# A change to a kernel

A Trainium2 kernel in raw Bass. Each change is traced through the code before it is run; then its result is given, and at the end why.

## The inputs

From the reference program:

~~~python
D_MODEL = 1024
BATCH = 1
SEQ = 1024
DEPTH = 1
N_ATTN_HEADS = 8
ATTN_HEAD_DIM = 64
N_KV_GROUPS = 2
Q_LORA_RANK = 256
N_IDX_HEADS = 8
IDX_HEAD_DIM = 64
TOPK_MAX = 256
Q_BLOCK = 128
N_BUCKETS = 32
MAX_DISTANCE = 128
N_REC_HEADS = 4
REC_HEAD_DIM = 128
CHUNK = 64
FFN_HIDDEN = -(-8 * D_MODEL // (3 * 256)) * 256
ATTN_WIDTH = N_ATTN_HEADS * ATTN_HEAD_DIM
KV_WIDTH = N_KV_GROUPS * ATTN_HEAD_DIM
IDX_Q_WIDTH = N_IDX_HEADS * IDX_HEAD_DIM
REC_WIDTH = N_REC_HEADS * REC_HEAD_DIM
IN_SPLITS = [Q_LORA_RANK, KV_WIDTH, KV_WIDTH, IDX_HEAD_DIM, N_IDX_HEADS,
             REC_WIDTH, REC_WIDTH, REC_WIDTH, REC_WIDTH, 2 * D_MODEL]
IN_WIDTH = sum(IN_SPLITS)
IN_POINTS = [int(p) for p in np.cumsum(IN_SPLITS)[:-1]]
EPS = 1e-6
kernel_name = "hybrid_dsa_hgrn2_gated_block"
_drawn_inputs = setup_inputs
def setup_inputs(seed: int = 0) -> dict:
    key = jax.random.key(seed)
    ks = jax.random.split(key, 20)
    f32 = jnp.float32
    def w(k, shape, fan_in):
        return jax.random.normal(k, shape, f32) * (fan_in ** -0.5)
    def gain(k, shape):
        return 1.0 + 0.02 * jax.random.normal(k, shape, f32)
    return {
        "x": jax.random.normal(ks[0], (BATCH, SEQ, D_MODEL), f32),
        "c": jax.random.normal(ks[1], (BATCH, D_MODEL), f32),
        "w_ada": w(ks[2], (DEPTH, D_MODEL, 6 * D_MODEL), D_MODEL),
        "b_ada": 0.02 * jax.random.normal(ks[3], (DEPTH, 6 * D_MODEL), f32),
        "norm1_w": gain(ks[4], (DEPTH, D_MODEL)),
        "w_in": w(ks[5], (DEPTH, D_MODEL, IN_WIDTH), D_MODEL),
        "q_norm_w": gain(ks[6], (DEPTH, Q_LORA_RANK)),
        "w_uq": w(ks[7], (DEPTH, Q_LORA_RANK, ATTN_WIDTH), Q_LORA_RANK),
        "w_uq_idx": w(ks[8], (DEPTH, Q_LORA_RANK, IDX_Q_WIDTH), Q_LORA_RANK),
        "rel_bias": 0.5 * jax.random.normal(ks[9], (N_BUCKETS, N_ATTN_HEADS), f32),
        "lb_logits": 0.5 * jax.random.normal(ks[10], (DEPTH + 1, REC_WIDTH), f32),
        "rec_norm_w": gain(ks[11], (DEPTH, REC_HEAD_DIM)),
        "w_branch_attn": w(ks[12], (DEPTH, ATTN_WIDTH, D_MODEL), ATTN_WIDTH),
        "w_branch_rec": w(ks[13], (DEPTH, REC_WIDTH, D_MODEL), REC_WIDTH),
        "w_out": w(ks[14], (DEPTH, D_MODEL, D_MODEL), D_MODEL),
        "norm2_w": gain(ks[15], (DEPTH, D_MODEL)),
        "w_ffn_gate": w(ks[16], (DEPTH, D_MODEL, FFN_HIDDEN), D_MODEL),
        "w_ffn_up": w(ks[17], (DEPTH, D_MODEL, FFN_HIDDEN), D_MODEL),
        "w_ffn_down": w(ks[18], (DEPTH, FFN_HIDDEN, D_MODEL), FFN_HIDDEN),
        "final_norm_w": gain(ks[19], (D_MODEL,)),
    }
def setup_inputs(seed=0):
    import zlib
    import numpy as np
    out = dict(_drawn_inputs(seed))
    spreads = {}
    factors = {'norm1_w': 5.87,
     'q_norm_w': 8.0,
     'lb_logits': 5.801,
     'rec_norm_w': 8.0,
     'norm2_w': 15.811,
     'final_norm_w': 7.777,
     'rel_bias': 6.254}
    for name, (base, spread) in spreads.items():
        noise = np.random.default_rng([zlib.crc32(name.encode()), seed]).standard_normal(out[name].shape)
        drawn = base * np.exp(spread * noise) if base else spread * noise
        out[name] = __import__('jax').numpy.asarray(drawn.astype(out[name].dtype))
    for name, factor in factors.items():
        out[name] = (out[name] * factor).astype(out[name].dtype)
    return out
~~~

## The kernel

This version passes the check below. Parts that the changes do not touch are left out, as marked.

~~~python
import math
from contextlib import ExitStack
import numpy as np
import concourse.bass as bass
from concourse import mybir
F32 = mybir.dt.float32
F32R = mybir.dt.float32r
I32 = mybir.dt.int32
U8 = mybir.dt.uint8
ALU = mybir.AluOpType
ACT = mybir.ActivationFunctionType
AX = mybir.AxisListType
P = 128
SEQ = 1024
D = 1024
KD = D // P
NT = SEQ // P
HALF = 512
NH = 8
HD = 64
LORA = 256
# ... lines 22 to 29 left out
EPS = 1e-6
C_CQ, C_K, C_V, C_KI, C_WI = 0, 256, 384, 512, 576
C_RQ, C_RF, C_RI, C_RG, C_GATE = 584, 1096, 1608, 2120, 2632
# ... lines 33 to 36 left out
class Ring:
    def __init__(self, slots):
        self.order, self.src, self.dst, self.slot, self.full, self.free = [], {}, {}, {}, {}, {}
        self.fills, self.last = [0] * slots, [(None, None)] * slots
    def add(self, name, slot, src, dst, done, over=None):
        self.order.append(name)
        self.src[name], self.dst[name], self.slot[name] = src, dst, slot
        self.fills[slot] += len(dst) if isinstance(dst, list) else 1
        self.full[name] = 16 * self.fills[slot]
        free = {}
        for s in over or [slot]:
            now, before = self.last[s]
            if now != done:
                now, before = done, now
            self.last[s] = (now, before)
            if before:
                free[before[0].name] = max(before, free.get(before[0].name, before), key=lambda x: x[1])
        self.free[name] = list(free.values())
# ... lines 55 to 58 left out
def build(nc, ctx, T):
    def sb(name, shape, dt=F32):
        return ctx.enter_context(nc.sbuf_tensor(name, shape, dt))
    def sem(name):
        return ctx.enter_context(nc.semaphore(name))
# ... lines 64 to 69 left out
    def at(off, *dims):
        n = 1
        for d in dims:
            n *= d
        ap = arena[:, off:off + n]
        if len(dims) == 2:
            ap = ap.rearrange("p (a b) -> p a b", a=dims[0])
        if len(dims) == 3:
            ap = ap.rearrange("p (a b c) -> p a b c", a=dims[0], b=dims[1])
        return ap
    A0, B0, C0, D0, E0, F0, G0, H0 = 0, 8192, 12288, 16384, 20480, 25088, 29184, 43520
# ... lines 81 to 87 stand in the diff
    kT = [at(D0, SEQ), at(D0 + 1024, SEQ)]
    kiT = at(D0 + 2048, SEQ)
    v_tok = at(D0 + 3072, NT, P)
# ... lines 91 to 93 left out
    cqT = at(G0 + 2048, 2, SEQ)
# ... lines 95 to 98 left out
    sgT = [at(G0 + 1024 * i, SEQ) for i in range(2)]
    rqT = [at(G0 + 2048 + 1024 * i, SEQ) for i in range(2)]
    kkT = at(G0 + 4096, SEQ)
    cumT = at(G0 + 5120, SEQ)
    expT = [at(G0 + 6144 + 1024 * i, SEQ) for i in range(2)]
    zT = [at(G0 + 8192 + 1024 * i, SEQ) for i in range(2)]
    bias_rev = at(G0 + 8192, NH, 256)
# ... lines 106 to 112 stand in the diff
    o_sq = at(G0 + 4096, NT * RW)
    s_buf = [at(G0 + 4096 + 1024 * i, SEQ) for i in range(2)]
    p_buf = [at(G0 + 6144 + 1024 * i, SEQ) for i in range(2)]
# ... lines 116 to 144 left out
    ring_uq = [at(H0 + 1024 * i, 2, 512) for i in range(4)]
# ... lines 146 to 149 left out
    c_wide = sb("c_wide", [P, KD, P])
# ... lines 151 to 157 left out
    ss = sb("ss", [P, 64])
    rstd = sb("rstd", [P, 64])
# ... lines 160 to 163 left out
    lvl_mask = sb("lvl_mask", [P, 8, P], U8)
# ... lines 165 to 179 left out
    bank = [pp[i // 2][:, (i % 2) * 512:(i % 2) * 512 + 512] for i in range(8)]
# ... lines 181 to 195 left out
    mask_loaded = sem("mask_loaded")
# ... lines 197 to 208 left out
    brow_ready = sem("brow_ready")
    pj_full = sem("pj_full")
# ... lines 211 to 224 stand in the diff
    sc_added = sem("sc_added")
    sc_masked = sem("sc_masked")
# ... lines 227 to 241 left out
    ks_read = sem("ks_read")
    ada_loaded = [sem(f"ada_loaded{j}") for j in range(4)]
    part_full = sem("part_full")
    part_ready = sem("part_ready")
# ... lines 246 to 248 left out
    turned_dve = sem("turned_dve")
    h_ready = sem("h_ready")
    hT_hi_ready = sem("hT_hi_ready")
    hT_lo_first = sem("hT_lo_first")
    hT_lo_second = sem("hT_lo_second")
# ... lines 254 to 259 stand in the diff
    cum_ready = sem("cum_ready")
    diff_ready = sem("diff_ready")
# ... lines 262 to 267 left out
    lv_full = sem("lv_full")
    lv_free = sem("lv_free")
# ... lines 270 to 277 stand in the diff
    grow_ready = sem("grow_ready")
    near_ready = sem("near_ready")
# ... lines 280 to 301 left out
    res_full = sem("res_full")
    res_gated = sem("res_gated")
# ... lines 304 to 311 stand in the diff
    h2_hi_ready = sem("h2_hi_ready")
    h2_ready = sem("h2_ready")
# ... lines 314 to 318 left out
    dn_gated = sem("dn_gated")
# ... lines 320 to 336 stand in the diff
    ring = Ring(4)
    ADA_COLS = [0, D, HALF, D + HALF] + [D * part + HALF * j for part in (3, 4, 2, 5) for j in range(2)]
# ... lines 339 to 343 left out
    E = {}
    def plan_split(name, src, dst):
        s = len(ring.order) % 2
        E[name] = len(E)
        ring.add(name, s, src(s), dst(s), (e_lo_ready, len(E)))
    def plan_tile(name, c0):
        plan_split(name, lambda s: wtile(w_in, c0), lambda s: ring_buf[:, s])
# ... lines 351 to 356 left out
    def plan_rf_rq(h):
        plan_tile(("rf", h), C_RF + h * P)
        plan_tile(("rq", h), C_RQ + h * P)
    def plan_gates(q):
        for j in range(4):
            plan_tile(("gate", q, j), C_GATE + (4 * q + j) * P)
# ... lines 363 to 372 stand in the diff
    plan_gates(0)
    plan_rf_rq(2)
    plan_gates(1)
    plan_rf_rq(3)
    plan_gates(2)
    plan_gates(3)
    plan_ada(4, 12)
# ... lines 380 to 386 stand in the diff
    def split_views(name):
        e, s = E[name], ring.slot[name]
        if name[0] == "a":
            cut = lambda ap: ap.rearrange("p (k c) -> p k c", c=512)[:, :, 0:LORA + P + NIH]
# ... lines 391 to 400 left out
    def split_hi(act, n, i=0, per=0):
# ... lines 402 to 404 left out
        act.activation(w_hi[n % 2][:, :], raw[:, n % 4, :], ACT.Copy).then_inc(hi_ready, 1)
# ... lines 406 to 433 left out
    def _(sp):
# ... lines 435 to 445 left out
        sp.dma_start(rb_sb[:, :], T["rel_bias"]).then_inc(rb_loaded, 16)
        sp.dma_start(bk_sb, T["bucket_steps"]).then_inc(rb_loaded, 16)
        for t in range(NT):
            sp.dma_start(x_tok[:, t, :], x_d[t]).then_inc(x_loaded[t], 16)
        sp.dma_start(mask_wide.bitcast(I32), T["level_masks"].rearrange("p (u t) -> p u t", u=8)).then_inc(mask_loaded, 16)
        def load(name):
# ... lines 452 to 454 left out
            for to, of in zip(dst, src) if isinstance(dst, list) else [(dst, src)]:
                sp.dma_start(to, of).then_inc(ring_full[ring.slot[name]], 16)
        def load_from(a, b):
            for name in ring.order[ring.order.index(a):ring.order.index(b)]:
                load(name)
        def ada_columns(j):
            for q in range(4):
# ... lines 462 to 479 stand in the diff
            sp.wait_ge(spilled[i], 16 * 8)
# ... lines 481 to 485 left out
        for r, c0 in enumerate((2 * D, 5 * D)):
            sp.dma_start(gb_rows[:, r, :], T["b_ada"][:, c0:c0 + D].broadcast_to([P, D])).then_inc(gb_loaded, 16)
# ... lines 488 to 544 left out
        for hf in range(2):
# ... lines 546 to 560 left out
    def _(pool):
# ... lines 562 to 571 left out
        def second_rest(k):
            pool.wait_ge(hT_hi_ready, k + 1)
            pool.tensor_tensor(hT_lo[:, k, HALF:SEQ], h_raw[:, k, HALF:SEQ], hT_hi[:, k, HALF:SEQ].bitcast(F32), ALU.subtract).then_inc(hT_lo_second, 1)
        def split_rests(a, b):
            for e in range(E[a], E[b] + 1):
                name = E_NAMES[e]
# ... lines 578 to 598 stand in the diff
            if h:
                pool.wait_ge(ro_full, 2 * h)
            pool.tensor_scalar(kkT, sgT[h % 2], -1.0, 1.0, ALU.mult, ALU.add).then_inc(kk_ready, 1)
# ... lines 602 to 604 left out
        def differences(h, u):
# ... lines 606 to 618 left out
            nb = SEQ // (2 * m)
# ... lines 620 to 626 stand in the diff
        forget(1)
        split_rests(("rg", 2), ("gate", 0, 0))
# ... lines 629 to 672 left out
    def _(act):
        steps = [0]
        def link(ins):
            steps[0] += 1
            ins.then_inc(act_step, 1)
            act.wait_ge(act_step, steps[0])
        def evac(g, out, in_, f=ACT.Copy, **kw):
            act.wait_ge(pj_full, g + 1)
            act.activation(out, in_, f, **kw).then_inc(pj_free, 1)
        hi_done = [0]
        def split_to(last):
            while hi_done[0] <= last:
                e = hi_done[0]
                name = E_NAMES[e]
                raw_tile, hi, _ = split_views(name)
                act.wait_ge(ring_full[ring.slot[name]], ring.full[name])
                if e >= 2:
                    act.wait_ge(*E_USED[e - 2])
                act.activation(hi, raw_tile, ACT.Copy).then_inc(e_hi_ready, 1)
                hi_done[0] += 1
# ... lines 693 to 698 left out
        act.activation(c_act[:, :], vcol[:, V_C:V_C + KD], ACT.Silu).then_inc(cact_ready, 1)
        act.wait_ge(brow_full, 1)
        act.activation(brow[:, :], bank[6][0:NH, 0:384], ACT.Copy).then_inc(brow_ready, 1)
        for half in range(2):
            for t in range(4 * half, 4 * half + 4):
                act.wait_ge(x_loaded[t], 16)
# ... lines 705 to 712 stand in the diff
            act.activation(h_raw[:, k, hf * HALF:(hf + 1) * HALF], bank[2 + g % 4], ACT.Copy).then_inc(turned_act, 1)
        act.wait_ge(lb_ready, 1)
        act.activation(lb_e[:, :], lb_e[:, :], ACT.Exp).then_inc(lbe_ready, 1)
        def part_copy(j):
# ... lines 717 to 732 stand in the diff
        for k in range(4, KD):
            round_h(k)
        for hf in range(2):
            cols = slice(hf * HALF, (hf + 1) * HALF)
            act.wait_ge(pj_full, G_B + hf + 1)
            act.activation(kT[0][0:HD, cols], bank[hf][0:HD, :], ACT.Copy)
            act.activation(kT[1][HD:P, cols], bank[hf][HD:P, :], ACT.Copy).then_inc(pj_free, 1)
        split_to(E[("a", 0)])
        for hf in range(2):
            evac(G_B + 2 + hf, kiT[:, hf * HALF:(hf + 1) * HALF], bank[2 + hf])
        split_to(E[("a", 1)])
        def wait_rows(n, t):
            if t == 7:
                act.wait_ge(rows_used, 4 * (n + 1))
            else:
# ... lines 748 to 753 stand in the diff
            if t >= 3:
                act.wait_ge(cqsq_done, t - 2)
# ... lines 756 to 767 stand in the diff
            spills[0] += 1
            if n >= 2:
                act.wait_ge(spilled[n % 2], 16 * (n // 2))
            if in_ is None:
                evac(g, over[n % 2], bank[g % 2], f)
                act.wait_ge(pj_free, g + 1)
            else:
                act.activation(over[n % 2], in_, f).then_inc(ks_read, 1)
                act.wait_ge(ks_read, g)
# ... lines 777 to 779 left out
        for b in SCORED:
            n = P * (b + 1)
            for h in range(NIH):
                act.wait_ge(sc_full, i + 1)
                if i >= 2:
# ... lines 785 to 790 stand in the diff
        def rfq(h):
            for k, (dst, f) in enumerate(((sgT[h % 2], ACT.Sigmoid), (rqT[h % 2], ACT.Silu))):
                split_ahead((("rf", "rq")[k], h))
                for hf in range(2):
                    g = G_RFQ[h] + 2 * k + hf
                    evac(g, dst[:, hf * HALF:(hf + 1) * HALF], bank[g % 2], f)
        def logf(h):
            act.wait_ge(f_ready, h + 1)
            act.wait_ge(kk_ready, h + 1)
            act.activation(sgT[h % 2], sgT[h % 2], ACT.Ln).then_inc(g_ready, 1)
# ... lines 801 to 816 left out
        def last_keys(h):
            for k in range(2):
                act.wait_ge(kl_full, 2 * h + k + 1)
                act.activation(kl_tok[:, 4 * k:4 * k + 4, :], bank[2 + k].rearrange("p (c t) -> p c t", t=P),
                               ACT.Copy).then_inc(kl_free, 1)
        def rec_out(h):
            for k in range(2):
                act.wait_ge(ro_full, 2 * h + k + 1)
                act.activation(ri_tok[:, 4 * k:4 * k + 4, h * P:(h + 1) * P], bank[2 + k].rearrange("p (c t) -> p c t", t=P),
                               ACT.Copy).then_inc(ro_free, 1)
        gT = gates_d.rearrange("(m p) t -> m p t", p=P)
        def half(x):
# ... lines 829 to 833 left out
            if name[0] == "gate":
                to_dram(g, ACT.Sigmoid, gT[4 * name[1] + name[2], :, cols])
            elif name[0] == "rf":
                evac(g, sgT[name[1] % 2][:, cols], bank[g % 2], ACT.Sigmoid)
# ... lines 838 to 844 stand in the diff
            wait_rows(1, t)
            act.activation(ri_tok[:, t, :], bank[t], ACT.Copy).then_inc(ks_read, 1)
        rfq(1)
        split_to(E[("gate", 0, 0)])
# ... lines 849 to 852 left out
        for h in range(RH):
# ... lines 854 to 860 left out
            for i in range(UNITS):
# ... lines 862 to 865 left out
                for x in half_after(h, i):
                    half(x)
# ... lines 868 to 875 stand in the diff
            act.activation(rec_hi[:, h, k * HALF:(k + 1) * HALF], bank[2 + n % 2], ACT.Copy,
                           scale=vcol[:, V_RN:V_RN + 1]).then_inc(rt_free, 1)
        for j in range(4):
            act.wait_ge(bias_full, j + 1)
            act.activation(bias8[:, 2 * j:2 * j + 2, :], bank[j % 2].rearrange("p (h j) -> p h j", h=2), ACT.Copy).then_inc(bias_ready, 1)
# ... lines 881 to 898 left out
        def attn_out(b):
            act.wait_ge(at_full, b + 1)
            act.activation(attn_hi[:, :, ORDER[b] * P:(ORDER[b] + 1) * P], bank[b % 2].rearrange("p (c t) -> p c t", t=P), ACT.Copy).then_inc(attn_hi_ready, 1)
# ... lines 902 to 912 left out
        def stationary_hi(st, src):
            hi = mix_hi if st < ST_DN else hid_hi
            act.activation(hi[st % 2][:, :], src, ACT.Copy).then_inc(st_hi, 1)
        def square(t):
            act.wait_ge(x1_ready, t + 1)
            if t:
                act.wait_ge(sq4_done, t)
# ... lines 920 to 927 stand in the diff
                for t in range(4):
# ... lines 929 to 936 left out
        for g in range(2 * KD):
# ... lines 938 to 943 left out
            act.activation(h2_hi[:, k, hf * HALF:(hf + 1) * HALF], h2_tmp[g % 2], ACT.Copy).then_inc(h2_hi_ready, 1)
        def two_hidden(i):
            for j in range(2):
                for hf in range(2):
# ... lines 948 to 953 left out
                    act.activation(silu_buf[2 * j + hf], bank[4 * j + hf], ACT.Silu).then_inc(silu_ready, 1)
# ... lines 955 to 967 left out
        def final_sums(hf):
            for t in range(4 * hf, 4 * hf + 4):
                act.wait_ge(x2_ready, t + 1)
# ... lines 971 to 978 stand in the diff
        down_steps(1, range(2))
# ... lines 980 to 986 left out
    def _(pe):
        def use(name):
            pe.wait_ge(ring_full[ring.slot[name]], ring.full[name])
        def product(out, pairs):
            for k, (a, b) in enumerate(pairs):
                last = pe.matmul(out, a, b, start=(k == 0), stop=(k == len(pairs) - 1))
            return last
# ... lines 994 to 1003 left out
        def ada_chunk(j, out):
            for q in range(4):
                use(("ada", j, q))
                for k in range(2):
                    last = pe.matmul(out, c_wide[:, 2 * q + k, :], ring_uq[ring.slot[("ada", j, q)]][:, k, :], start=(q + k == 0), stop=(q == 3 and k == 1))
# ... lines 1009 to 1019 stand in the diff
            for c in range(4):
                last = pe.matmul(bank[7][:, P + 4 * j + c:P + 4 * j + c + 1], part_sb[j % 2][:, c * P:(c + 1) * P], pick[:, :], start=True, stop=True)
            last.then_inc(col_full, 1)
        for g in range(16):
            hf, k = divmod(g, KD)
            pe.wait_ge(xn_ready, 4 * hf + 4)
            if g >= 4:
                pe.wait_ge(turned_dve if g % 2 else turned_act, (g - 4) // 2 + 1)
            turn4(bank[2 + g % 4], [x_tok[:, 4 * hf + t, k * P:(k + 1) * P] for t in range(4)]).then_inc(tr_full, 1)
        pe.wait_ge(cwide_ready, 1)
        pe.wait_ge(vcol_ready, 1)
# ... lines 1031 to 1036 stand in the diff
            e = E[name]
            pe.wait_ge(e_lo_ready, e + 1)
            for k in ks:
                pe.wait_ge(hT_lo_first, k + 1)
                pe.wait_ge(hT_lo_second, k + 1)
                for hf in range(2):
# ... lines 1043 to 1045 left out
                    if k == KD - 1:
                        last.then_inc(pj_full, 1)
# ... lines 1048 to 1058 stand in the diff
            for q in range(4):
                e = E[(name, q)]
# ... lines 1061 to 1068 left out
                    elif q == 3:
                        last.then_inc(ks_full, 1)
# ... lines 1071 to 1081 stand in the diff
            for hf in range(2):
# ... lines 1083 to 1093 stand in the diff
            turn4(bank[2 + n], [cq_tok[:, 4 * hf + t, kk * P:(kk + 1) * P] for t in range(4)]).then_inc(cqt_full, 1)
        use("uqi")
# ... lines 1096 to 1103 stand in the diff
            m, hf = divmod(x, 2)
            g = G_UQ + x
            pe.wait_ge(pj_free, g - 1)
            product(bank[g % 2], [(w_q[:, k, m * P:(m + 1) * P], cqT[:, k, hf * HALF:(hf + 1) * HALF]) for k in range(2)]).then_inc(pj_full, 1)
# ... lines 1108 to 1120 left out
        def rfq(h):
            one_tile(("rf", h), G_RFQ[h])
            one_tile(("rq", h), G_RFQ[h] + 2)
        def half(x):
# ... lines 1125 to 1153 left out
        def rec_first(h):
# ... lines 1155 to 1157 left out
            else:
                pe.wait_ge(sc_relu, len(SCORED) * NIH)
                pe.wait_ge(ks_read, 3 * NT)
# ... lines 1161 to 1169 left out
        def rec_last(h):
            pe.wait_ge(lv_free, LV * h + LV)
            pe.wait_ge(state_ready, h + 1)
            for k in range(2):
                for c in range(4 * k, 4 * k + 4):
                    pairs = [(pT_rec[:, c, :], ri_tok[:, c, h * P:(h + 1) * P])]
                    if c:
# ... lines 1177 to 1183 stand in the diff
        rfq(1)
        pe.wait_ge(pj_free, G_RFQ[1] + 4)
        pe.wait_ge(ks_read, 2 * NT)
# ... lines 1187 to 1316 left out
        def hidden(j, m, hf, i=0):
# ... lines 1318 to 1355 left out
    def _(dve):
        steps = [0]
        def link(ins):
            steps[0] += 1
            ins.then_inc(dve_step, 1)
            dve.wait_ge(dve_step, steps[0])
        link(dve.memset(scan_gate[:, :], 1.0))
        link(dve.memset(scan_gate[:, 0:SEQ:P], 0.0))
        link(dve.memset(pT_rec, 0.0))
        dve.wait_ge(vt_full, 1)
# ... lines 1366 to 1373 stand in the diff
        dve.tensor_tensor(lb_e[:, 0:RH], lb0, lb[:, :], ALU.subtract)
        dve.tensor_tensor(lb_e[:, RH:2 * RH], lb1, lb[:, :], ALU.subtract).then_inc(lb_ready, 1)
        dve.wait_ge(ident_ready, 1)
        dve.tensor_reduce(pick[:, :], ident[:, 0:P:32], AX.X, ALU.add).then_inc(pick_ready, 1)
        def turned(g):
            hf, k = divmod(g, KD)
            dve.wait_ge(tr_full, g + 1)
# ... lines 1381 to 1388 stand in the diff
        for g in range(1, 16, 2):
# ... lines 1390 to 1394 left out
        dve.tensor_scalar(one_lb[:, :], lb[:, :], -1.0, 1.0, ALU.mult, ALU.add).then_inc(lb_ready, 1)
# ... lines 1396 to 1404 left out
        dve.wait_ge(ident_ready, 1)
# ... lines 1406 to 1411 stand in the diff
            dve.wait_ge(turned_act, 8)
            dve.wait_ge(turned_dve, 8)
            dve.wait_ge(col_full, 2 * half + 2)
            link(dve.tensor_tensor(mod[:, four], a[:, 0:4], vcol[:, V_BADA + 4 * half:V_BADA + 4 * half + 4], ALU.add))
            link(dve.tensor_tensor(gain1[:, four], a[:, 4:8], vcol[:, V_BADA + 8 + 4 * half:V_BADA + 12 + 4 * half], ALU.add))
            dve.scalar_tensor_tensor(gain1[:, four], gain1[:, four], 1.0, vcol[:, V_N1 + 4 * half:V_N1 + 4 * half + 4], ALU.add, ALU.mult).then_inc(mod_read, 1)
            dve.wait_ge(mod_read, half + 1)
            for k in range(4 * half, 4 * half + 4):
                dve.tensor_scalar(h_raw[:, k, :], h_raw[:, k, :], gain1[:, k:k + 1], mod[:, k:k + 1], ALU.mult, ALU.add).then_inc(h_ready, 1)
                if k % 4:
# ... lines 1422 to 1429 stand in the diff
            kk, hf = divmod(n, 2)
            dve.wait_ge(cqt_full, n + 1)
            dve.tensor_scalar(cqT[:, kk, hf * HALF:(hf + 1) * HALF], bank[2 + n], vcol[:, V_QN + kk:V_QN + kk + 1], None,
                              ALU.mult).then_inc(cqt_free, 1)
        topk_steps = [0, 0, 0]
        i = 0
        for b in SCORED:
            n = P * (b + 1)
            for h in range(NIH):
# ... lines 1439 to 1441 left out
                else:
                    dve.wait_ge(sc_added, i)
                    ins = dve.scalar_tensor_tensor(W[b], relu_buf[i % 2][:, 0:n], wi[:, b, h:h + 1], W[b], ALU.mult, ALU.add)
                ins.then_inc(sc_added, 1)
                i += 1
        def topk(blocks, first=0, last=TOPK // 8):
# ... lines 1448 to 1463 left out
            for j, b in enumerate(blocks):
                dve.wait_ge(topk_step, topk_steps[j])
                dve.tensor_scalar(W[b], W[b], (PICKED + NONCAUSAL) / 2, MASKED, ALU.is_gt, ALU.mult).then_inc(topk_done, 1)
        def cumulate(h):
# ... lines 1468 to 1470 left out
            dve.tensor_tensor_scan(cumT, scan_gate[:, :], sgT[h % 2], 0.0, ALU.mult, ALU.add).then_inc(cum_ready, 1)
        def weigh(h, u):
# ... lines 1473 to 1475 left out
            e = expT[n % 2]
# ... lines 1477 to 1483 stand in the diff
            if u == 1:
# ... lines 1485 to 1487 left out
                dve.tensor_tensor(z, kkT, e, ALU.mult).then_inc(z_ready, 1)
# ... lines 1489 to 1496 left out
            dve.tensor_tensor(z4[:, :, 1, :], q4[:, :, 1, :], e4[:, :, 1, :], ALU.mult).then_inc(z_ready, 1)
# ... lines 1498 to 1511 left out
        def carry(h):
            for c in range(NT - 1):
                if c % 4 == 0:
                    dve.wait_ge(u_full, 2 * h + c // 4 + 1)
                add = bank[4 + c // 4][:, (c % 4) * P:(c % 4 + 1) * P]
                if c == 0:
                    link(dve.tensor_copy(states[:, 1, :], add))
                else:
                    ins = dve.scalar_tensor_tensor(states[:, c + 1, :], states[:, c, :], decay[:, c:c + 1], add, ALU.mult, ALU.add)
# ... lines 1521 to 1534 left out
        for h in range(RH):
# ... lines 1536 to 1548 left out
            place(h, 7)
# ... lines 1550 to 1557 stand in the diff
        dve.wait_ge(on_ready, 1)
        dve.wait_ge(rg_loaded, 16)
        dve.tensor_tensor(rg_tok, ri_tok, rg_tok, ALU.mult).then_inc(on_ready, 1)
# ... lines 1561 to 1564 left out
        dve.tensor_tensor(g1_row, pp[2][:, :], gb_rows[:, 0, :], ALU.add).then_inc(grow_ready, 1)
        dve.tensor_tensor(g2_row, pp[3][:, :], gb_rows[:, 1, :], ALU.add).then_inc(grow_ready, 1)
        dve.wait_ge(on_ready, 2)
        for n in range(2 * RH):
# ... lines 1569 to 1571 left out
            dve.scalar_tensor_tensor(rec_lo[:, h, cols], bank[2 + n % 2], vcol[:, V_RN:V_RN + 1], rec_hi[:, h, cols].bitcast(F32),
                                     ALU.mult, ALU.subtract).then_inc(rt_lo, 1)
# ... lines 1574 to 1628 left out
        for m in range(KD):
# ... lines 1630 to 1632 left out
            for r in range(2):
                dve.wait_ge(w_used if r else y_full, m + 1)
                ins = dve.tensor_tensor(y_tmp[:, r, :], pp[2 * (m % 2) + r][:, :], gate_in[m % 2][:, r, :], ALU.mult)
            ins.then_inc(y_gated, 1)
            dve.wait_ge(y_gated, m + 1)
            dve.tensor_tensor(mixT[:, m * SEQ:(m + 1) * SEQ], y_tmp[:, 0, :], y_tmp[:, 1, :], ALU.add).then_inc(mix_ready, 1)
# ... lines 1639 to 1643 left out
        def gate_rows(t, full, last_step, tmp, gate, gated, added):
# ... lines 1645 to 1650 left out
            dve.tensor_tensor(tmp[t % 2], pp[t % 4][:, :], gate, ALU.mult).then_inc(gated, 1)
        def gate_res(t):
# ... lines 1653 to 1660 stand in the diff
            for t in range(4 * hf, 4 * hf + 4):
                dve.tensor_scalar(xn2[t], x1[:, t, :], rstd[:, 8 + t:9 + t], None, ALU.mult).then_inc(xn2_ready, 1)
# ... lines 1663 to 1690 left out
        for hf in range(2):
# ... lines 1692 to 1699 left out
        def two_hidden(i):
            for j in range(2):
                split_lo(dve, S_FF + 2 * j + 2, i, 4)
                for hf in range(2):
# ... lines 1704 to 1708 left out
                    dve.tensor_tensor(hidT[:, bass.ds(i * (2 * SEQ) + (j * SEQ + hf * HALF), HALF)], bank[4 * j + 2 + hf], silu_buf[2 * j + hf],
                                      ALU.mult).then_inc(hid_ready, 1)
# ... lines 1711 to 1719 left out
        def gate_down(t):
# ... lines 1721 to 1728 stand in the diff
        down_steps(0, range(2))
# ... lines 1730 to 1778 left out
~~~

## The check

Each version is built for the chip and then run in the instruction-level simulator with its race detector on. The run must end, and the outputs must be finite and agree with the reference within bounds. A version can fail by a data race, a semaphore race, a deadlock, NaN or inf, wrong values, a read of memory that it has not written, or a refusal by the build. The simulator fills memory that was never written with NaN and refuses most reads of bytes that still belong to an earlier tile.

## Change 1, to the kernel above

~~~diff
--- before.py
+++ after.py
@@ -81,7 +81,7 @@
     hT_hi, hT_lo = rounded("hT_hi", A0, KD, SEQ), rounded("hT_lo", B0, KD, SEQ)
     x_tok = at(G0, NT, D)
     h_raw = own("h_raw", B0, KD, SEQ)
-    ada_buf = [at(o, KD, HALF) for o in (D0, F0, G0, G0 + 4096)]
+    ada_buf = [at(o, KD, HALF) for o in (D0, F0, A0 + 4096, G0 + 8192)]
     part_sb = [at(E0 + 3072 + HALF * i, HALF) for i in range(2)]
     qT = at(B0, 4, SEQ)
     qiT = at(F0, 4, SEQ)
@@ -106,7 +106,7 @@
     flip = at(G0 + 10240, P)
     qaT = at(G0 + 10240, SEQ)
     gb_rows = at(G0 + 11264, 2, D)
-    mask_wide = at(G0 + 11264, 8, P)
+    mask_wide = at(G0 + 13312, 8, P)
     kl_tok = at(G0 + 11264, NT, P)
     pT_rec = at(G0 + 12288, NT, P)
     states = at(G0 + 13312, NT, P)
@@ -211,14 +211,12 @@
     pj_free = sem("pj_free")
     tr_full = sem("tr_full")
     xsq_done = sem("xsq_done")
-    std1_done = sem("std1_done")
-    ssum1 = sem("ssum1")
+    root_ready = sem("root_ready")
+    mean_ready = sem("mean_ready")
     xn_ready = sem("xn_ready")
     lbe_ready = sem("lbe_ready")
     lb_ready = sem("lb_ready")
     cqsq_done = sem("cqsq_done")
-    ssum2 = sem("ssum2")
-    std2_done = sem("std2_done")
     cqn_ready = sem("cqn_ready")
     sc_full = sem("sc_full")
     sc_relu = sem("sc_relu")
@@ -254,6 +252,8 @@
     cqt_full = sem("cqt_full")
     cqt_free = sem("cqt_free")
     k_copied = sem("k_copied")
+    qi_full = sem("qi_full")
+    qi_free = sem("qi_free")
     f_ready = sem("f_ready")
     kk_ready = sem("kk_ready")
     g_ready = sem("g_ready")
@@ -270,8 +270,6 @@
     ro_full = sem("ro_full")
     ro_free = sem("ro_free")
     osq_ready = sem("osq_ready")
-    ssum3 = sem("ssum3")
-    std3_done = sem("std3_done")
     on_ready = sem("on_ready")
     rt_full = sem("rt_full")
     rt_free = sem("rt_free")
@@ -304,8 +302,6 @@
     x1_ready = sem("x1_ready")
     x1_stored = [sem(f"x1_stored{i}") for i in range(2)]
     sq4_done = sem("sq4_done")
-    ssum4 = sem("ssum4")
-    std4_done = sem("std4_done")
     xn2_ready = sem("xn2_ready")
     t2_full = sem("t2_full")
     t2_read = sem("t2_read")
@@ -320,17 +316,18 @@
     x2_ready = sem("x2_ready")
     far_done = sem("far_done")
     sq5_done = sem("sq5_done")
-    ssum5 = sem("ssum5")
-    std5_done = sem("std5_done")
     y_ready = sem("y_ready")
     out_stored0 = sem("out_stored0")
     out_stored = sem("out_stored")
     fin_loaded = sem("fin_loaded")
     block = ctx.enter_context(nc.Block())
     G_B = 0
-    G_UQI = G_B + 4
-    G_UQ = G_UQI + 8
-    G_RFQ = [G_UQ + 8, G_UQ + 12, G_UQ + 24, G_UQ + 36]
+    G_RF0 = G_B + 4
+    G_UQ = G_RF0 + 2
+    G_RQ0 = G_UQ + 8
+    G_RFQ = [None, G_RQ0 + 2, G_RQ0 + 14, G_RQ0 + 26]
+    RF_DONE = [G_RF0 + 2] + [g + 2 for g in G_RFQ[1:]]
+    RQ_DONE = [G_RQ0 + 2] + [g + 4 for g in G_RFQ[1:]]
     G_GATE = [g + 4 for g in G_RFQ[1:]]
     G_GATE.append(G_GATE[2] + 8)
     G_END = G_GATE[3] + 8
@@ -363,10 +360,11 @@
     plan_tile("kk", C_K)
     plan_split("ki", lambda s: [wtile(w_in, C_KI, HD)] * 2, lambda s: [ring_buf[:, s, :, 0:HD], ring_buf[:, s, :, HD:P]])
     plan_rows("a", [(C_CQ, 256), (C_V, P), (C_WI, NIH)])
-    for name, done in (("uqi", G_UQI + 8), ("uq", G_UQ + 8)):
+    plan_tile(("rf", 0), C_RF)
+    for name, done in (("uqi", (qi_full, 8)), ("uq", (pj_full, G_UQ + 8))):
         slot = len(ring.order) % 2
-        ring.add(name, slot, T["w_uq_idx" if name == "uqi" else "w_uq"][0].rearrange("(k p) c -> p k c", p=P), ring_uq[slot], (pj_full, done))
-    plan_rf_rq(0)
+        ring.add(name, slot, T["w_uq_idx" if name == "uqi" else "w_uq"][0].rearrange("(k p) c -> p k c", p=P), ring_uq[slot], done)
+    plan_tile(("rq", 0), C_RQ)
     plan_rows("ri", [(C_RI, RW)])
     plan_rf_rq(1)
     plan_rows("rg", [(C_RG, RW)])
@@ -380,7 +378,7 @@
     E_NAMES = list(E)
     E_GROUP = {"kk": G_B, "ki": G_B + 2}
     for h in range(RH):
-        E_GROUP[("rf", h)], E_GROUP[("rq", h)] = G_RFQ[h], G_RFQ[h] + 2
+        E_GROUP[("rf", h)], E_GROUP[("rq", h)] = RF_DONE[h] - 2, RQ_DONE[h] - 2
     for q in range(4):
         E_GROUP.update({("gate", q, j): G_GATE[q] + 2 * j for j in range(4)})
     E_USED = [(pj_full, E_GROUP[n] + 2) if n in E_GROUP else (rows_used, 4 * ("a", "ri", "rg").index(n[0]) + n[1] + 1) for n in E_NAMES]
@@ -462,18 +460,17 @@
                 src = w_ada[2 * q * P:2 * (q + 1) * P, ADA_COLS[j]:ADA_COLS[j] + HALF].rearrange("(k p) c -> p k c", p=P)
                 sp.dma_start(ada_buf[j][:, 2 * q:2 * q + 2, :], src).then_inc(ada_loaded[j], 16)
         ada_columns(0)
+        load_from("kk", ("a", 0))
         ada_columns(1)
-        load_from("kk", ("a", 0))
-        sp.wait_ge(tr_full, 16)
         ada_columns(2)
         ada_columns(3)
         sp.wait_ge(brow_ready, 1)
         sp.dma_start(bias_d, brow[:, :]).then_inc(brow_stored, 16)
-        load_from(("a", 0), "uqi")
+        load_from(("a", 0), ("rf", 0))
         sp.wait_ge(pj_free, G_B + 2)
         sp.dma_start(kT[0][HD:P, :], kT[0][0:HD, :]).then_inc(k_copied, 16)
         sp.dma_start(kT[1][0:HD, :], kT[1][HD:P, :]).then_inc(k_copied, 16)
-        load_from("uqi", ("ada", 4, 0))
+        load_from(("rf", 0), ("ada", 4, 0))
         sp.wait_ge(pj_full, G_END)
         load_from(("ada", 4, 0), ("ada", 5, 0))
         for i in range(2):
@@ -578,21 +575,20 @@
                 raw_tile, hi, lo = split_views(name)
                 pool.wait_ge(e_hi_ready, e + 1)
                 pool.tensor_tensor(lo, raw_tile, hi.bitcast(F32), ALU.subtract).then_inc(e_lo_ready, 1)
-        split_rests("kk", "kk")
-        second_rest(0)
-        second_rest(1)
-        split_rests("ki", "ki")
-        for k in range(2, KD):
+        split_rests("kk", "ki")
+        for k in range(KD):
             second_rest(k)
-        split_rests(("a", 0), ("a", 3))
+        split_rests(("a", 0), ("rf", 0))
         for n, b in enumerate(SCORED):
+            if n == 1:
+                split_rests(("rq", 0), ("rq", 0))
             pool.wait_ge(sc_added, NIH * (n + 1))
             diag = W[b][:, b * P:(b + 1) * P]
             pool.affine_select(out=diag, in_=diag, compare_op=ALU.is_ge, fill=NONCAUSAL, base=0,
                                pattern=[[-1, P]], channel_multiplier=1).then_inc(sc_masked, 1)
         def forget(h):
             pool.wait_ge(lb_ready, 1)
-            pool.wait_ge(pj_free, G_RFQ[h] + 2)
+            pool.wait_ge(pj_free, RF_DONE[h])
             pool.tensor_scalar(sgT[h % 2], sgT[h % 2], one_lb[:, h:h + 1], lb[:, h:h + 1], ALU.mult, ALU.add).then_inc(f_ready, 1)
         def keep(h):
             pool.wait_ge(f_ready, h + 1)
@@ -620,7 +616,6 @@
             ref = a4[:, :, 0, m - 1:m].broadcast_to([P, nb, m])
             pool.tensor_tensor(e4[:, :, 0, :], ref, a4[:, :, 0, :], ALU.subtract)
             pool.tensor_tensor(e4[:, :, 1, :], a4[:, :, 1, :], ref, ALU.subtract).then_inc(diff_ready, 1)
-        split_rests(("rf", 0), ("rq", 0))
         forget(0)
         keep(0)
         split_rests(("ri", 0), ("rg", 1))
@@ -705,8 +700,8 @@
                 if t:
                     act.wait_ge(xsq_done, t)
                 act.activation(sq_junk, x_tok[:, t, :], ACT.Square, accum_out=ss[:, t:t + 1]).then_inc(xsq_done, 1)
-            act.wait_ge(ssum1, half + 1)
-            act.activation(rstd[:, 4 * half:4 * half + 4], ss[:, 8 + 4 * half:12 + 4 * half], ACT.Sqrt).then_inc(std1_done, 1)
+            act.wait_ge(mean_ready, half + 1)
+            act.activation(rstd[:, 4 * half:4 * half + 4], ss[:, 8 + 4 * half:12 + 4 * half], ACT.Sqrt).then_inc(root_ready, 1)
         for g in range(0, 16, 2):
             hf, k = divmod(g, KD)
             act.wait_ge(tr_full, g + 1)
@@ -717,16 +712,14 @@
             act.wait_ge(part_full, j + 1)
             if j >= 2:
                 act.wait_ge(col_full, j - 1)
-            act.activation(part_sb[j % 2], bank[6], ACT.Copy).then_inc(part_ready, 1)
+            act.activation(part_sb[j % 2], bank[6 - j % 2], ACT.Copy).then_inc(part_ready, 1)
         def round_h(k):
             act.wait_ge(h_ready, k + 1)
             act.activation(hT_hi[:, k, :], h_raw[:, k, :], ACT.Copy).then_inc(hT_hi_ready, 1)
         part_copy(0)
+        split_to(E["ki"])
         part_copy(1)
-        split_to(E["kk"])
-        round_h(0)
-        split_to(E["ki"])
-        for k in range(1, 4):
+        for k in range(4):
             round_h(k)
         part_copy(2)
         part_copy(3)
@@ -748,6 +741,8 @@
                 act.wait_ge(ks_full, 7 * n + t + 1)
         split_to(E[("a", 3)])
         for t in range(NT):
+            if t == 4:
+                split_to(E[("rf", 0)])
             wait_rows(0, t)
             ps = bank[t]
             act.activation(sq_junk[:, 256 * (t % 4):256 * (t % 4) + LORA], ps[:, 0:LORA], ACT.Square, accum_out=ss[:, 16 + t:17 + t]).then_inc(cqsq_done, 1)
@@ -756,12 +751,14 @@
             act.activation(cq_tok[:, t, :], ps[:, 0:LORA], ACT.Copy)
             act.activation(v_tok[:, t, :], ps[:, 256:384], ACT.Copy)
             act.activation(wi[:, t, :], ps[:, 384:392], ACT.Copy, scale=(NIH ** -0.5) * (HD ** -0.5)).then_inc(ks_read, 1)
-        act.wait_ge(ssum2, 1)
-        act.activation(rstd[:, 16:24], ss[:, 24:32], ACT.Sqrt).then_inc(std2_done, 1)
+        act.wait_ge(mean_ready, 3)
+        act.activation(rstd[:, 16:24], ss[:, 24:32], ACT.Sqrt).then_inc(root_ready, 1)
         for m in range(4):
             for hf in range(2):
-                g = G_UQI + 2 * m + hf
-                evac(g, qiT[:, m, hf * HALF:(hf + 1) * HALF], bank[g % 2])
+                act.wait_ge(qi_full, 2 * m + hf + 1)
+                act.activation(qiT[:, m, hf * HALF:(hf + 1) * HALF], bank[6 + hf], ACT.Copy).then_inc(qi_free, 1)
+        for hf in range(2):
+            evac(G_RF0 + hf, sgT[0][:, hf * HALF:(hf + 1) * HALF], bank[hf], ACT.Sigmoid)
         spills = [0]
         def to_dram(g, f, dst, in_=None, over=spill):
             n = spills[0]
@@ -785,6 +782,8 @@
                     act.wait_ge(sc_added, i - 1)
                 act.activation(relu_buf[i % 2][:, 0:n], pp[1 + i % 3][:, 0:n], ACT.Relu).then_inc(sc_relu, 1)
                 i += 1
+                if i == 12:
+                    split_to(E[("rq", 0)])
                 if i % 6 == 0:
                     x = i // 6 - 1
                     to_dram(G_UQ + x, ACT.Copy, qD[x // 2, :, (x % 2) * HALF:(x % 2 + 1) * HALF], over=spill_q)
@@ -838,7 +837,9 @@
             else:
                 act.wait_ge(z_ready, (name[1] - 1) * UNITS)
                 evac(g, rqT[name[1] % 2][:, cols], bank[g % 2], ACT.Silu)
-        rfq(0)
+        for hf in range(2):
+            evac(G_RQ0 + hf, rqT[0][:, hf * HALF:(hf + 1) * HALF], bank[hf], ACT.Silu)
+        split_to(E[("ri", 0)])
         logf(0)
         split_to(E[("rf", 1)])
         for t in range(NT):
@@ -868,8 +869,8 @@
             rec_out(h)
         act.wait_ge(ro_free, 2 * RH)
         act.activation(o_sq, ri_tok.rearrange("p t c -> p (t c)"), ACT.Square).then_inc(osq_ready, 1)
-        act.wait_ge(ssum3, 1)
-        act.activation(rstd[:, 32:64], ss[:, 32:64], ACT.Sqrt).then_inc(std3_done, 1)
+        act.wait_ge(mean_ready, 4)
+        act.activation(rstd[:, 32:64], ss[:, 32:64], ACT.Sqrt).then_inc(root_ready, 1)
         for n in range(8):
             h, k = divmod(n, 2)
             act.wait_ge(rt_full, n + 1)
@@ -920,8 +921,8 @@
             act.activation(sq_tmp, x1[:, t, :], ACT.Square, accum_out=ss[:, t:t + 1]).then_inc(sq4_done, 1)
             act.dma_start(x1_d[t], x1[:, t, :]).then_inc(x1_stored[t // 4], 16)
         def root(hf):
-            act.wait_ge(ssum4, hf + 1)
-            act.activation(rstd[:, 4 * hf:4 * hf + 4], ss[:, 8 + 4 * hf:12 + 4 * hf], ACT.Sqrt).then_inc(std4_done, 1)
+            act.wait_ge(mean_ready, hf + 5)
+            act.activation(rstd[:, 4 * hf:4 * hf + 4], ss[:, 8 + 4 * hf:12 + 4 * hf], ACT.Sqrt).then_inc(root_ready, 1)
         for i in range(2 * KD):
             th, k = divmod(i, KD)
             if i == 13:
@@ -971,8 +972,8 @@
                 if t:
                     act.wait_ge(sq5_done, t)
                 act.activation(sq2_tmp, x1b[:, t, :], ACT.Square, accum_out=ss[:, 16 + t:17 + t]).then_inc(sq5_done, 1)
-            act.wait_ge(ssum5, hf + 1)
-            act.activation(rstd[:, 16 + 4 * hf:20 + 4 * hf], ss[:, 24 + 4 * hf:28 + 4 * hf], ACT.Sqrt).then_inc(std5_done, 1)
+            act.wait_ge(mean_ready, hf + 7)
+            act.activation(rstd[:, 16 + 4 * hf:20 + 4 * hf], ss[:, 24 + 4 * hf:28 + 4 * hf], ACT.Sqrt).then_inc(root_ready, 1)
         down_steps(0, range(2))
         with act.Fori(0, DN_LOOP) as i:
             down_steps(0, range(2, 6), i)
@@ -1009,11 +1010,11 @@
                 last.then_inc(ada_done, 1)
         def ada_parts(j):
             pe.wait_ge(ada_loaded[j], 64)
-            pe.wait_ge(part_ready if j else brow_ready, j or 1)
+            pe.wait_ge(part_ready if j >= 2 else brow_ready, j - 1 if j >= 2 else 1)
             for r in range(2):
                 for g in range(4):
                     k = 4 * r + g
-                    last = pe.matmul(bank[6][32 * g:32 * g + 32, :], c_wide[:, k, 0:32], ada_buf[j][:, k, :], start=(r == 0), stop=(r == 1))
+                    last = pe.matmul(bank[6 - j % 2][32 * g:32 * g + 32, :], c_wide[:, k, 0:32], ada_buf[j][:, k, :], start=(r == 0), stop=(r == 1))
             last.then_inc(part_full, 1)
         def ada_cols(j):
             pe.wait_ge(part_ready, j + 1)
@@ -1031,6 +1032,7 @@
         pe.wait_ge(pick_ready, 1)
         ada_parts(0)
         ada_cols(0)
+        pe.wait_ge(turned_dve, 8)
         ada_parts(1)
         ada_cols(1)
         def key_part(name, b0, ks):
@@ -1048,11 +1050,11 @@
         pe.wait_ge(turned_act, 8)
         pe.wait_ge(turned_dve, 8)
         key_part("kk", 0, range(4))
+        ada_parts(2)
+        ada_parts(3)
+        ada_cols(2)
+        ada_cols(3)
         key_part("ki", 2, range(4))
-        ada_parts(2)
-        ada_cols(2)
-        ada_parts(3)
-        ada_cols(3)
         key_part("kk", 0, range(4, KD))
         key_part("ki", 2, range(4, KD))
         def token_major(n, name, width):
@@ -1071,11 +1073,6 @@
         pe.wait_ge(pj_free, G_B + 4)
         pe.wait_ge(mod_read, 2)
         token_major(0, "a", LORA + P + NIH)
-        def featmajor(g0, w, rhs, kn):
-            for hf in range(2):
-                g = g0 + hf
-                pe.wait_ge(pj_free, g - 1)
-                product(bank[g % 2], [(w(k), rhs[:, k, hf * HALF:(hf + 1) * HALF]) for k in range(kn)]).then_inc(pj_full, 1)
         def one_tile(name, g0):
             e = E[name]
             pe.wait_ge(e_lo_ready, e + 1)
@@ -1083,11 +1080,14 @@
                 g = g0 + hf
                 if g >= 2:
                     pe.wait_ge(pj_free, g - 1)
+                if g - G_RF0 in (0, 1):
+                    pe.wait_ge(ks_read, g - G_RF0 + 1)
                 if g - G_RFQ[1] in (0, 1):
                     pe.wait_ge(ks_read, NT + 1 + g % 2)
                 cols = slice(hf * HALF, (hf + 1) * HALF)
                 split_product(bank[g % 2], [(e_hi[e % 2][:, k * P:(k + 1) * P], e_lo[e % 2][:, k * P:(k + 1) * P],
                                              hT_hi[:, k, cols], hT_lo[:, k, cols]) for k in range(KD)]).then_inc(pj_full, 1)
+        one_tile(("rf", 0), G_RF0)
         pe.wait_ge(cqn_ready, 1)
         for n in range(4):
             kk, hf = divmod(n, 2)
@@ -1096,8 +1096,11 @@
         w_qi = ring_uq[ring.slot["uqi"]]
         pe.wait_ge(cqt_free, 4)
         for m in range(4):
-            featmajor(G_UQI + 2 * m, lambda k: w_qi[:, k, m * P:(m + 1) * P], cqT, 2)
-        pe.wait_ge(pj_free, G_UQI + 8)
+            for hf in range(2):
+                if m:
+                    pe.wait_ge(qi_free, 2 * m + hf - 1)
+                product(bank[6 + hf], [(w_qi[:, k, m * P:(m + 1) * P], cqT[:, k, hf * HALF:(hf + 1) * HALF]) for k in range(2)]).then_inc(qi_full, 1)
+        pe.wait_ge(qi_free, 8)
         use("uq")
         w_q = ring_uq[ring.slot["uq"]]
         def query_half(x):
@@ -1177,7 +1180,7 @@
                         pairs.append((qaT[:, c * P:(c + 1) * P], states[:, c, :]))
                     last = product(bank[2 + k][:, (c % 4) * P:(c % 4 + 1) * P], pairs)
                 last.then_inc(ro_full, 1)
-        rfq(0)
+        one_tile(("rq", 0), G_RQ0)
         pe.wait_ge(pj_free, G_RFQ[1])
         pe.wait_ge(sc_relu, len(SCORED) * NIH)
         token_major(1, "ri", RW)
@@ -1366,8 +1369,6 @@
         dve.tensor_copy(vcol[:, :], bank[7][:, 0:V_END]).then_inc(vcol_ready, 1)
         dve.wait_ge(cact_ready, 1)
         dve.tensor_copy(c_wide[:, :, :], c_act[:, :].unsqueeze(2).broadcast_to([P, KD, P])).then_inc(cwide_ready, 1)
-        dve.wait_ge(mask_loaded, 16)
-        link(dve.tensor_copy(lvl_mask[:, :, :], mask_wide.bitcast(I32)))
         dve.wait_ge(vcol_ready, 1)
         lb0, lb1 = vcol[:, V_LB:V_LB + RH], vcol[:, V_LB + RH:V_LB + 2 * RH]
         link(dve.tensor_tensor(lb[:, :], lb0, lb1, ALU.max))
@@ -1381,8 +1382,8 @@
             dve.tensor_copy(h_raw[:, k, hf * HALF:(hf + 1) * HALF], bank[2 + g % 4]).then_inc(turned_dve, 1)
         for half in range(2):
             dve.wait_ge(xsq_done, 4 * half + 4)
-            dve.tensor_scalar(ss[:, 8 + 4 * half:12 + 4 * half], ss[:, 4 * half:4 * half + 4], 1.0 / D, EPS, ALU.mult, ALU.add).then_inc(ssum1, 1)
-            dve.wait_ge(std1_done, half + 1)
+            dve.tensor_scalar(ss[:, 8 + 4 * half:12 + 4 * half], ss[:, 4 * half:4 * half + 4], 1.0 / D, EPS, ALU.mult, ALU.add).then_inc(mean_ready, 1)
+            dve.wait_ge(root_ready, half + 1)
             link(dve.reciprocal(rstd[:, 8 + 4 * half:12 + 4 * half], rstd[:, 4 * half:4 * half + 4]))
             for t in range(4 * half, 4 * half + 4):
                 dve.tensor_scalar(x_tok[:, t, :], x_tok[:, t, :], rstd[:, 8 + t:9 + t], None, ALU.mult).then_inc(xn_ready, 1)
@@ -1406,6 +1407,8 @@
         def first_rest(k):
             dve.wait_ge(hT_hi_ready, k + 1)
             dve.tensor_tensor(hT_lo[:, k, 0:HALF], h_raw[:, k, 0:HALF], hT_hi[:, k, 0:HALF].bitcast(F32), ALU.subtract).then_inc(hT_lo_first, 1)
+        dve.wait_ge(mask_loaded, 16)
+        link(dve.tensor_copy(lvl_mask[:, :, :], mask_wide.bitcast(I32)))
         for half in range(2):
             four = slice(4 * half, 4 * half + 4)
             a = bank[7][:, P + 8 * half:P + 8 * half + 8]
@@ -1422,8 +1425,8 @@
                     first_rest(k - 1)
             first_rest(4 * half + 3)
         dve.wait_ge(ks_read, NT)
-        dve.tensor_scalar(ss[:, 24:32], ss[:, 16:24], 1.0 / LORA, EPS, ALU.mult, ALU.add).then_inc(ssum2, 1)
-        dve.wait_ge(std2_done, 1)
+        dve.tensor_scalar(ss[:, 24:32], ss[:, 16:24], 1.0 / LORA, EPS, ALU.mult, ALU.add).then_inc(mean_ready, 1)
+        dve.wait_ge(root_ready, 3)
         link(dve.reciprocal(rstd[:, 24:32], rstd[:, 16:24]))
         dve.tensor_tensor(cq_tok, cq_tok, rstd[:, 24:32].unsqueeze(2).broadcast_to([P, NT, LORA]), ALU.mult).then_inc(cqn_ready, 1)
         for n in range(4):
@@ -1477,7 +1480,7 @@
             if u == 0:
                 if h:
                     dve.wait_ge(ro_full, 2 * h)
-                dve.wait_ge(pj_free, G_RFQ[h] + 4)
+                dve.wait_ge(pj_free, RQ_DONE[h])
                 dve.tensor_tensor(qaT, q, e, ALU.mult).then_inc(z_ready, 1)
                 return
             z = zT[(nz + u - 1) % 2]
@@ -1550,8 +1553,8 @@
             choose(h, 7)
         dve.wait_ge(osq_ready, 1)
         link(dve.tensor_reduce(ss[:, 32:64], o_sq.rearrange("p (n c) -> p n c", c=P), AX.X, ALU.add))
-        dve.tensor_scalar(ss[:, 32:64], ss[:, 32:64], 1.0 / P, EPS, ALU.mult, ALU.add).then_inc(ssum3, 1)
-        dve.wait_ge(std3_done, 1)
+        dve.tensor_scalar(ss[:, 32:64], ss[:, 32:64], 1.0 / P, EPS, ALU.mult, ALU.add).then_inc(mean_ready, 1)
+        dve.wait_ge(root_ready, 4)
         link(dve.reciprocal(rstd[:, 32:64], rstd[:, 32:64]))
         o3 = at(F0, NT * RH, P)
         dve.tensor_tensor(o3, o3, rstd[:, 32:64].unsqueeze(2).broadcast_to([P, NT * RH, P]), ALU.mult).then_inc(on_ready, 1)
@@ -1653,8 +1656,8 @@
             gate_rows(t, res_full, S_WO + KD * (t // 4 + 1), res_tmp, g1_row, res_gated, x1_ready)
         def norm2(hf):
             dve.wait_ge(sq4_done, 4 * hf + 4)
-            dve.tensor_scalar(ss[:, 8 + 4 * hf:12 + 4 * hf], ss[:, 4 * hf:4 * hf + 4], 1.0 / D, EPS, ALU.mult, ALU.add).then_inc(ssum4, 1)
-            dve.wait_ge(std4_done, hf + 1)
+            dve.tensor_scalar(ss[:, 8 + 4 * hf:12 + 4 * hf], ss[:, 4 * hf:4 * hf + 4], 1.0 / D, EPS, ALU.mult, ALU.add).then_inc(mean_ready, 1)
+            dve.wait_ge(root_ready, hf + 5)
             link(dve.reciprocal(rstd[:, 8 + 4 * hf:12 + 4 * hf], rstd[:, 4 * hf:4 * hf + 4]))
             if hf == 0:
                 dve.wait_ge(x1_stored[0], 16 * 4)
@@ -1721,8 +1724,8 @@
             gate_rows(t, dn_full, S_DN + KF * (t // 4 + 1), res2_tmp, g2_row, dn_gated, x2_ready)
         def final_norm(hf):
             dve.wait_ge(sq5_done, 4 * hf + 4)
-            dve.tensor_scalar(ss[:, 24 + 4 * hf:28 + 4 * hf], ss[:, 16 + 4 * hf:20 + 4 * hf], 1.0 / D, EPS, ALU.mult, ALU.add).then_inc(ssum5, 1)
-            dve.wait_ge(std5_done, hf + 1)
+            dve.tensor_scalar(ss[:, 24 + 4 * hf:28 + 4 * hf], ss[:, 16 + 4 * hf:20 + 4 * hf], 1.0 / D, EPS, ALU.mult, ALU.add).then_inc(mean_ready, 1)
+            dve.wait_ge(root_ready, hf + 7)
             link(dve.reciprocal(rstd[:, 24 + 4 * hf:28 + 4 * hf], rstd[:, 16 + 4 * hf:20 + 4 * hf]))
             for t in range(4 * hf, 4 * hf + 4):
                 dve.scalar_tensor_tensor(x1b[:, t, :], x1b[:, t, :], rstd[:, 24 + t:25 + t], fin_row, ALU.mult, ALU.mult).then_inc(y_ready, 1)
~~~

### Trace

1. Hunks in order.
- `ada_buf[2]` moves to A0+4096 and `ada_buf[3]` to G0+8192. `mask_wide` moves to G0+13312.
- Ten norm semaphores become `mean_ready` and `root_ready`. `qi_full` and `qi_free` are new.
- Group numbers: G_RF0, G_RQ0, RF_DONE and RQ_DONE appear; G_UQI goes.
- The ring plan puts `("rf",0)` before uqi and `("rq",0)` after uq.
- SP loads kk and ki before `ada_columns(1)` and drops the `tr_full` wait.
- Pool reorders its rests.
- ACT: `part_copy` reads banks 6/5; splits move; qi leaves banks 6/7; rf0 is evacuated before scoring.
- PE: parts in banks 6/5, new key and part order, rf0 after `token_major(0)`, qi in banks 6/7.
- DVE: the mask copy comes later; new waits.

2. Arena arithmetic. `ada_buf[2]` is words 4096..8191, which is `hT_hi` k=4..7. `ada_buf[3]` is G0+8192..G0+12287, above `x_tok` (G0..G0+8191), so the removed `tr_full` wait protected nothing that is still overlapped. `pT_rec`, zeroed early by DVE, starts at G0+12288: disjoint. `mask_wide` is G0+13312..G0+14335 and ends at 43520 = H0. It shares bytes with `states`, which DVE writes in `carry`, after its linked mask copy. `gb_rows` ends at G0+13312.

3. Can `round_h(4)` overwrite `ada_buf[2]` too early? It waits `h_ready` 5. DVE gives that only after `col_full` 4, which needs `ada_cols(3)`, later on PE than `ada_parts(2)`. `round_h(0..3)` ends at word 4095. Closed.

4. Ada banks. Bank 5 last held transposes with g%4==3, all read by DVE; PE waits `turned_dve` 8 before `ada_parts(1)`. Bank 6 waits `brow_ready`. `ada_parts(2)` waits `part_ready` 1 (bank 6 read), `ada_parts(3)` waits 2 (bank 5 read). `part_sb[0]` is rewritten after `col_full` 1 and `part_sb[1]` after 2. Does `ada_cols(2)` write bank 7 while DVE reads it? PE first passes `key_part("kk", 0, range(4))`, which waits `hT_lo_first` 4, after DVE's bank 7 reads for half 0. For half 1 DVE waits `col_full` 4, and `token_major(0)` waits `mod_read` 2. No collision.

5. Start-up cycle? `part_copy(1)` now follows `split_to(E["ki"])`. Those two splits need only the ring loads of kk and ki, first in slots 0 and 1, issued on SP after `ada_columns(0)`. Pool then has kk and ki rests, then `second_rest(0)`, which needs `round_h(0)`. DVE releases h 0..3 after `col_full` 2. ACT rounds 0..3, PE runs kk k=0..3, parts 2 and 3, and ACT copies them. PE's cols wait `part_ready` 3 and 4. Every wait has an earlier producer.

6. Numbers: G_RF0=4, G_UQ=6, G_RQ0=14, G_RFQ=[None,16,28,40]. RF_DONE=[6,18,30,42] and RQ_DONE=[16,20,32,44]. E_GROUP gives rf0=4, rq0=14, rf1=16, rq1=18. PE's `pj_full` order is four keys, rf0 (5,6), uq (7..14), rq0 (15,16); ACT evacuates in that order. Parities stay even at each start. No printed line indexes G_RFQ[0]; the left-out lines cannot be tested.

7. rf0 split. E indices: kk 0, ki 1, a0..a3 2..5, rf0 6, rq0 7, ri0 8. Ring slots: rf0 0, uqi 1, uq 0, rq0 1, ri0 0. At t==4 ACT waits for rf0's load and `rows_used` 3. The load needs `e_lo_ready` 5 (a2), which Pool gives without ACT going further. ACT has by then seen `ks_full` 4, raised in the q==3 pass, so a2 is used. Pool's rest makes `e_lo_ready` 7, releasing uq's load and PE's `one_tile`. No cycle.

8. rf0 banks 0 and 1: does PE overwrite token rows unread? `ks_read` 1 and 2 are waited for g=4 and 5, matching t=0 and 1, and each increment is on the last of ACT's reads. ScalarE is strict FIFO, by the Trainium skill's ScalarE/PSUM description. `pj_free` 3 and 4 were also waited. Closed.

9. qi banks 6 and 7. Their token rows are read before `ks_read` 8, which DVE waits before `cqn_ready`; PE waits that. m=1 waits `qi_free` 1 and 2; m=3 waits 5 and 6. ACT reads bank 6+hf at `qi_full` 2m+hf+1: 1,2 at first, 7,8 last. PE waits `qi_free` 8 before scoring takes banks 2..7; `cqt_free` 4 covers 2..5. Query half x=0 in bank 0 waits `pj_free` 5, the rf0 evacuation; x=1 waits 6; x=7 waits 12.

10. `sgT[0]` (G0..G0+1023) is now written before scoring. `cqT` is at G0+2048, disjoint. ACT has passed `qi_full` 8 by then, so the transposes that read `cq_tok` are complete whatever address it has. Whether `relu_buf`, the spill buffers or `W` lie in G0..G0+1023 depends on left-out lines. Pool's `forget(0)` waits `pj_free` 6, the second evacuation.

11. rq0: the load waits `qi_full` 8. ACT splits at i==12, with `rows_used` 4 already met. Pool, after `sc_added` 8, waits `e_hi_ready` 8. ACT reaching i=12 needs `sc_added` up to 10 from DVE; the printed DVE loop has no wait on Pool there. PE's rq0 uses g=14,15, waiting `pj_free` 13,14. ri0's load waits `pj_full` 14, its split `pj_full` 6; ri1's split waits `pj_full` 16. ACT's ri0 split comes before `logf(0)`, and Pool does `forget(0)` and `keep(0)` first with no need of ACT's ri0 split. `token_major(1)` waits `pj_free` 16.

12. Merged semaphores. `mean_ready` rises on DVE: 1,2 (norm1), 3 (cq), 4 (recurrence), 5,6 (norm2), 7,8 (final). ACT waits `half + 1`, 3, 4, `hf + 5`, `hf + 7`. `root_ready` rises on ACT in the same order and DVE waits equal values. One producer each, each round answered before the next, so no foreign increment can satisfy a wait.

13. The mask copy loses its early place on DVE but keeps `mask_loaded` 16; the neighbouring `c_wide` copy and the vector rows do not read `lvl_mask`. The early DMAs into A0+4096 and G0+8192 now run beside the squares. `sq_junk` and `bk_sb` have left-out addresses; no printed line puts an early user there.

14. No fault follows from the printed lines. The riskiest new access is `ada_buf[2]` inside `hT_hi`, closed by DVE's `dve.wait_ge(col_full, 2 * half + 2)`. The residual doubt is an unseen alias under the earlier `sgT[0]` write or the earlier ada DMAs, which would be a data race. The forecast is a pass.

Verdict before the run: it passes the check (chance of passing: 81 in 100).

### Result

The version passed the check. It also gave the right result on a Trainium2 chip.

## Why change 1 passed

A near version failed with a data race:

~~~text
PsumBankConflict: PSUM bank conflict (core 0): PE WRITE(pp2) and the earlier DVE READ(pp2) both use PSUM bank 5, partitions 0-31, and nothing orders them: the earlier instruction is DVE instruction #29 and engine PE is only synchronized with DVE instructions through #27.
Prior Instruction I-8662 : DVE TensorCopy wait:S[tr_full]>=16 out=[dt.float32@h_raw_51_set+7680:[[8192, 128], [1, 512]]] in=[dt.float32@pp2_set+512:[[1024, 128], [1, 512]]]  update:S[turned_dve]++1
[cut]
~~~

From that version to this one:

~~~diff
--- before.py
+++ after.py
@@ -842,5 +842,5 @@
         split_to(E[("ri", 0)])
         logf(0)
-        split_to(E[("ri", 1)])
+        split_to(E[("rf", 1)])
         for t in range(NT):
             wait_rows(1, t)
@@ -1033,4 +1033,5 @@
         ada_parts(0)
         ada_cols(0)
+        pe.wait_ge(turned_dve, 8)
         ada_parts(1)
         ada_cols(1)
~~~

The change sends odd-numbered parts to a second bank: `bank[6 - j % 2]` puts `ada_parts(1)` in bank 5. That bank is also a transpose target through `bank[2 + g % 4]`, for g = 3, 7, 11 and 15, all copied out by DVE. The transpose loop's last wait, at g = 15, is `turned_dve` 6. It does not cover the last two DVE copies, g = 13 and g = 15. The new `pe.wait_ge(turned_dve, 8)` covers both before bank 5 is written.

The near version lacks that line. Its message names a PE write of pp2 against DVE instruction #29, waiting `tr_full` >= 16 and writing `h_raw` at offset 7680 (k = 7, second half), so g = 15 in bank 5. PE was synchronized only through #27, which fits g = 11 and `turned_dve` 6. The 8/8 pair of waits before `key_part` comes too late.

In the kernel before the change every part used bank 6, outside the transpose banks. The rule is in the message and in the Trainium skill's PSUM page: two engines on one bank and quadrant must be ordered.

The near version also stopped its split at `("ri", 1)`. ACT would then likely wait in `wait_rows(1, t)` for products needing later ri splits. This was not run separately.

The trace in hindsight. The forecast was right. Step 4 decided it: bank 5 "last held transposes with g%4==3, all read by DVE", and PE waits `turned_dve` 8 before `ada_parts(1)`. The near run confirms that this wait is needed. The recounts agree: group starts 4, 6, 14, 16, 28, 40; `pj_free` 5, 6 and 12 for query halves 0, 1 and 7; `part_ready` 1 and 2; `sc_added` 10.

Step 14 ranked the `hT_hi` overlay as riskiest, though the near run failed at bank 5. Steps 10 and 13 left aliases of `sgT[0]` and the moved ada buffers open on left-out lines; the pass shows no race there in the simulator. Step 6 left hidden uses of `G_RFQ[0]` open, and the clean build and run settle that.

To carry over. When a product is moved to a PSUM bank that an earlier loop used, check that the writer waits for that bank's last reader; a loop that waits a few trips behind leaves its final reads uncovered.
